# A change to a kernel

A Trainium2 kernel in raw Bass. Each change is traced through the code before it is run; then its result is given, and at the end why.

## The inputs

From the reference program:

~~~python
D_MODEL = 1024
BATCH = 1
SEQ = 512
DEPTH = 1
MEM_LEN = 256
ATT_W = D_MODEL // 2
ATT_HD = 64
ATT_HEADS = ATT_W // ATT_HD
DILATED = ((128, 1), (512, 4), (2048, 16))
BLK = 128
ML_W = D_MODEL // 2
ML_HEADS = 4
ML_HD = ML_W // ML_HEADS
CHUNK = 128
CONV_K = 4
MIX_W = ATT_W + ML_W
SPLITS = [ATT_W, 2 * ATT_W, 3 * ATT_W, 3 * ATT_W + 2 * ML_W, 3 * ATT_W + 3 * ML_W, 3 * ATT_W + 4 * ML_W]
W_IN = 3 * ATT_W + 4 * ML_W + 2 * ML_HEADS
XA_HEADS = 4
XA_HD = D_MODEL // XA_HEADS
D_FF = ((8 * D_MODEL // 3 + 255) // 256) * 256
REL_BUCKETS = 32
REL_MAX_DIST = 2048
ALPHA = (2 * DEPTH) ** 0.25
BETA = (8 * DEPTH) ** -0.25
LN_EPS = 1e-5
NEG = -1e30
kernel_name = 'hymba_dilated_mlstm_macaron_deepnorm'
_drawn_inputs = setup_inputs
def setup_inputs(seed: int = 0) -> dict:
    key = jax.random.key(seed)
    ks = jax.random.split(key, 20)
    f32 = jnp.float32
    nrm = lambda k, shape, scale: jax.random.normal(k, shape, f32) * scale
    return {
        'x': nrm(ks[0], (BATCH, SEQ, D_MODEL), 1.0),
        'mem': nrm(ks[1], (BATCH, MEM_LEN, D_MODEL), 1.0),
        'rel_bias': nrm(ks[2], (REL_BUCKETS, ATT_HEADS), 0.1),
        'ln_g': 1.0 + nrm(ks[3], (DEPTH, 4, D_MODEL), 0.02),
        'ln_b': nrm(ks[4], (DEPTH, 4, D_MODEL), 0.02),
        'ffn_w_gate': nrm(ks[5], (DEPTH, 2, D_MODEL, D_FF), D_MODEL ** -0.5),
        'ffn_w_up': nrm(ks[6], (DEPTH, 2, D_MODEL, D_FF), D_MODEL ** -0.5),
        'ffn_w_down': nrm(ks[7], (DEPTH, 2, D_FF, D_MODEL), BETA * D_FF ** -0.5),
        'w_in': nrm(ks[8], (DEPTH, D_MODEL, W_IN), D_MODEL ** -0.5),
        'conv_w': nrm(ks[9], (DEPTH, CONV_K, 2 * ML_W), CONV_K ** -0.5),
        'conv_b': nrm(ks[10], (DEPTH, 2 * ML_W), 0.02),
        'ig_bias': nrm(ks[11], (DEPTH, ML_HEADS), 0.1),
        'fg_bias': jnp.linspace(3.0, 6.0, ML_HEADS, dtype=f32)[None] + nrm(ks[12], (DEPTH, ML_HEADS), 0.1),
        'ml_norm_g': 1.0 + nrm(ks[13], (DEPTH, ML_W), 0.02),
        'w_out': nrm(ks[14], (DEPTH, MIX_W, D_MODEL), BETA * MIX_W ** -0.5),
        'xq_w': nrm(ks[15], (DEPTH, D_MODEL, D_MODEL), D_MODEL ** -0.5),
        'xkv_w': nrm(ks[16], (DEPTH, D_MODEL, 2 * D_MODEL), D_MODEL ** -0.5),
        'xo_w': nrm(ks[17], (DEPTH, D_MODEL, D_MODEL), BETA * D_MODEL ** -0.5),
    }
def setup_inputs(seed=0):
    import zlib
    import numpy as np
    out = dict(_drawn_inputs(seed))
    spreads = {}
    factors = {'rel_bias': 8.0, 'conv_b': 8.0, 'ig_bias': 8.0, 'ml_norm_g': 8.0}
    for name, (base, spread) in spreads.items():
        noise = np.random.default_rng([zlib.crc32(name.encode()), seed]).standard_normal(out[name].shape)
        drawn = base * np.exp(spread * noise) if base else spread * noise
        out[name] = __import__('jax').numpy.asarray(drawn.astype(out[name].dtype))
    for name, factor in factors.items():
        out[name] = (out[name] * factor).astype(out[name].dtype)
    return out
~~~

## The kernel

This version passes the check below. Parts that the changes do not touch are left out, as marked.

~~~python
import math
from contextlib import ExitStack
import concourse.bass as bass
from concourse import mybir
F32 = mybir.dt.float32
F32R = mybir.dt.float32r
ALU = mybir.AluOpType
ACT = mybir.ActivationFunctionType
AXX = mybir.AxisListType.X
P = 128
LN_EPS = 1e-5
ALPHA = 2 ** 0.25
RAW = 3
SPL = 6
# ... lines 15 to 23 left out
        self.eng, self.sem, self.base, self.k = eng, sem, 0, 0
# ... lines 25 to 36 left out
def macaron_layer(nc, x, mem_cols, ln_g, ln_b, units, gate_cols, ig_bias, fg_bias, ml_g,
                  bias_by_key, lnm, conv_cols, g_rows, out):
    S, D = x.shape[1], x.shape[2]
    KT = D // P
# ... lines 41 to 43 left out
    AH = bias_by_key.shape[0]
    AW = D // 2
    HD = AW // AH
    PAIRS = AH // 2
    MH = ig_bias.shape[1]
    MW = D // 2
    XH = 4
    XSCALE = (D // XH) ** -0.5
    CK = conv_cols.shape[1] // KT - 1
    GW = 32 + MH
    NA = AH * NB
    NX = XH * NB
    assert (S, D, MB, MW // MH, KT, HD, CK) == (512, 1024, 2, P, 8, 64, 4)
    assert FT % 3 == 1 and (FT - TAIL) % SPL == 0 and SPL == 2 * RAW
    U_F1 = KT - 4
    U_VA = U_F1 + 3 * FT
    U_QK = U_VA + 4
    U_C0 = U_QK + 2 * PAIRS
    U_VM = U_C0 + 2
    U_C1 = U_VM + 4
    U_OM = U_C1 + 2
    U_C2 = U_OM + 4
    U_XK = U_C2 + 4
    U_WO = U_XK + KT
    U_XV = U_WO + KT
    U_XQ = U_XV + KT
    U_XO = U_XQ + KT
    U_F2 = U_XO + KT
    U_END = U_F2 + 3 * FT
# ... lines 73 to 78 stand in the diff
    G_C0 = G_QK + 2 * PAIRS
    G_VM = G_C0 + 2
    G_C1 = G_VM + NB
    G_OM = G_C1 + 2
    G_C2 = G_OM + NB
    G_CONV = [G_C0, G_C0 + 1, G_C1, G_C1 + 1, G_C2, G_C2 + 1, G_C2 + 2, G_C2 + 3]
    def evacuated(g):
        return g + 1 if g < G_QK else g + 1 - 2 * PAIRS
    ctx = ExitStack()
    with ctx:
        KB = 1024
        start = -(-nc.sbuf_base // 64) * 64
        size = (nc.sbuf_usable_end - start) // 64 * 64 - 64
        ctx.enter_context(nc.sbuf_tensor("slab", [P, (size + start - nc.sbuf_base) // 4], F32))
        cursor = [start]
        def at(name, shape, offset, dt=F32):
            return nc.alloc_sbuf_tensor_at(name, shape, dt, offset=offset)
        def sb(name, shape, dt=F32):
            n = 4
            for s in shape[1:]:
                n *= s
            t = at(name, shape, cursor[0], dt)
            cursor[0] += -(-n // 32) * 32
            assert cursor[0] <= start + size, "SBUF is full"
            return t
        xn = sb("xn", [P, NB, D])
        whi = [sb(f"whi{s}", [P, D], F32R) for s in range(SPL)]
        wlo = [sb(f"wlo{s}", [P, D], F32R) for s in range(SPL)]
        raw = [sb(f"raw{s}", [P, D]) for s in range(RAW)]
# ... lines 108 to 112 left out
        nmax = sb("nmax", [P, NA])
        rsum = sb("rsum", [P, NA])
        rinv = sb("rinv", [P, NA])
# ... lines 116 to 145 left out
        xth = [at("xth0", [P, KT, S], ar, F32R), at("xth1", [P, KT, S], ar + 32 * KB, F32R),
               at("xth2", [P, KT, S], ar, F32R), at("xth3", [P, KT, S], XTF[1], F32R)]
        xtl = [at("xtl0", [P, KT, S], ar + 16 * KB, F32R), at("xtl1", [P, KT, S], ar + 48 * KB, F32R),
# ... lines 149 to 179 left out
        ps = [ctx.enter_context(nc.psum_tensor(f"ps{b}", [P, 512], F32)) for b in range(8)]
        def sem(name):
            return ctx.enter_context(nc.semaphore(name))
        x_in = [sem(f"x_in{b}") for b in range(NB)]
        raw_in = [sem(f"raw_in{s}") for s in range(RAW)]
        wb_in = [sem(f"wb_in{s}") for s in range(2)]
        small_in = sem("small_in")
        mem_in = sem("mem_in")
        gb_in = sem("gb_in")
        wb_ready = sem("wb_ready")
        row_out = sem("row_out")
        pool_ok = sem("pool_ok")
        pool_step = sem("pool_step")
        hi_done = sem("hi_done")
        lo_done = sem("lo_done")
        unit_used = sem("unit_used")
        hhi_done = sem("hhi_done")
        hlo_done = sem("hlo_done")
        wg_hi_done = sem("wg_hi_done")
        wg_done = sem("wg_done")
        eg_ready = sem("eg_ready")
        h_done = sem("h_done")
        grp_done = sem("grp_done")
        acc_done = sem("acc_done")
        mean_done = sem("mean_done")
        rstd_done = sem("rstd_done")
        ln_done = sem("ln_done")
        out_ready = sem("out_ready")
# ... lines 208 to 213 stand in the diff
        kl_zeroed = sem("kl_zeroed")
        grow_ready = sem("grow_ready")
        f_ready = sem("f_ready")
        ig_done = sem("ig_done")
        fabs_done = sem("fabs_done")
        flog_done = sem("flog_done")
        rows_done = sem("rows_done")
        g_out = sem("g_out")
        gsp_in = sem("gsp_in")
        gcol_ready = sem("gcol_ready")
        acol_done = sem("acol_done")
        emin_done = sem("emin_done")
        lg_ready = sem("lg_ready")
        lg_done = sem("lg_done")
        nmax_done = sem("nmax_done")
        p_done = sem("p_done")
        tr_done = sem("tr_done")
        pt_done = sem("pt_done")
        pv_done = sem("pv_done")
        o_done = sem("o_done")
        ot_done = sem("ot_done")
        mt_ev = sem("mt_ev")
        conv_y = sem("conv_y")
        conv_tanh_done = sem("conv_tanh_done")
        conv_out = sem("conv_out")
        om_done = sem("om_done")
        gdiag_done = sem("gdiag_done")
        e_done = sem("e_done")
# ... lines 242 to 264 left out
        def _(sp):
            def load(c, i=None):
                if i is not None or c >= RAW:
                    sp.wait_ge(lo_done, lin(c - RAW + 1, SPL, i))
                src = units[c] if i is None else units[bass.ds(c + i * SPL, 1)].rearrange("a p c -> (a p) c")
                sp.dma_start(raw[c % RAW][:, :], src).then_inc(raw_in[c % RAW], 16)
# ... lines 271 to 275 left out
            for b in range(NB):
                for h in range(2):
                    c = slice(h * 512, h * 512 + 512)
# ... lines 279 to 282 left out
        def _(pool):
# ... lines 284 to 302 left out
            pool.wait_ge(unit_used, U_VA)
            pool.wait_ge(pool_ok, 2)
            for s in range(2):
                for e in range(2):
                    other = slice(HD - e * HD, P - e * HD)
# ... lines 308 to 326 left out
            pool.wait_ge(lg_done, NA)
            pool.dma_start(gsp[:, :, :], g_rows.partition_broadcast(P)).then_inc(gsp_in, 16)
            pool.wait_ge(gsp_in, 16)
            pool.wait_ge(tr_done, NA)
# ... lines 331 to 333 left out
            pool.wait_ge(pv_done, NA)
# ... lines 335 to 341 left out
        def _(pe):
            mm = nc.tensor.matmul
            def need(u, i=None):
                pe.wait_ge(lo_done, lin(u + 1, SPL, i))
            def three(dst, lh, ll, rh, rl, start, stop):
                mm(dst, lh, rh, start=start, stop=False)
                mm(dst, lh, rl, start=False, stop=False)
                return mm(dst, ll, rh, start=False, stop=stop)
            def cols_part(u, dst, xh, xl, k0, k1, rows=slice(None), used=True):
                s = u % SPL
                for k in range(k0, k1):
                    last = three(dst, whi[s][:, k * P:(k + 1) * P], wlo[s][:, k * P:(k + 1) * P],
                                 xh[:, k, rows], xl[:, k, rows], k == 0, k == KT - 1)
                if k1 == KT and used:
                    last.then_inc(unit_used, 1)
            def transpose_rows(n, b):
                pe.wait_ge(ln_done, NB * (n - 1) + b + 1)
                for k in range(KT):
                    last = nc.tensor.transpose(ps[2 * b + k // 4][:, (k % 4) * P:(k % 4 + 1) * P],
                                               xn[:, b, k * P:(k + 1) * P], ident[:, :])
                last.then_inc(xtr_done, 1)
            def ffn_up(n):
                u0, xh, xl = U_FFN[n], xth[3 * n], xtl[3 * n]
                def tile(f, i=None):
                    bank = 2 * (f % 3)
                    if i is not None or n or f >= 3:
                        pe.wait_ge(h_done, lin(FT * n + f - 2, 3, i))
                    need(u0 + 2 * f, i)
                    cols_part(u0 + 2 * f, ps[bank][:, :], xh, xl, 0, KT)
# ... lines 371 to 382 stand in the diff
                        pe.wait_ge(xlo_done, NB * 2 + 2 * half + 2)
                        rows = slice(half * 256, half * 256 + 256)
                        for u in range(4):
                            if half == 0:
                                need(u0 + u)
                            cols_part(u0 + u, ps[u][:, rows], xh, xl, 0, KT, rows, half == 1)
                            if half == 0 and u in (1, 2):
                                transpose_rows(3 * n, u + 1)
                tile(2)
                with pe.Fori(1, FT // 3) as i:
                    for f in range(3):
                        tile(f, i)
                tile(FT - 1)
            def product(n, k, b, start, stop, halves=(0, 1)):
                u0, nk, h0 = DOWN[n]
                u, s = u0 + k, (h0 + k) % SPL
                for half in halves:
                    c = slice(half * 512, half * 512 + 512)
                    last = three(ps[2 * b + half][:, :], hhi[s][:, b * P:(b + 1) * P],
                                 hlo[s][:, b * P:(b + 1) * P], whi[u % SPL][:, c], wlo[u % SPL][:, c],
                                 start, stop)
                return last
            def need_both(n, k, i=None):
                need(DOWN[n][0] + k, i)
                pe.wait_ge(hlo_done, lin(DOWN[n][2] + k + 1, SPL, i))
            def open_block(n, b, k0=0, k1=TAIL, used=False):
                for k in range(k0, k1):
                    if b == 3:
                        need_both(n, k)
                    last = product(n, k, b, k == 0, False)
                    if used:
                        last.then_inc(unit_used, 1)
            def down(n, order, first):
                nk = DOWN[n][1]
                def k_tile(k, i=None):
# ... lines 418 to 423 left out
                    last.then_inc(unit_used, 1)
# ... lines 425 to 434 left out
                for b in range(NB):
                    for half in range(2):
                        end = b == NB - 1 and half == 1
                        for k in range(nk - TAIL, nk):
                            if b == 0 and half == 0:
                                need_both(n, k)
                            last = product(n, k, b, False, k == nk - 1, (half,))
                            if end:
                                last.then_inc(unit_used, 1)
                        if not end:
                            last.then_inc(acc_done, 1)
                    if n < 3 and b in (1, 2):
                        transpose_rows(n + 1, b - 1)
            def rows_block(u0, b, dst, xh, xl):
                for t in range(4):
                    if b == 0:
                        need(u0 + t)
                    s = (u0 + t) % SPL
                    for kk in range(2):
                        k = 2 * t + kk
                        last = three(dst, xh[:, k, b * P:(b + 1) * P], xl[:, k, b * P:(b + 1) * P],
                                     whi[s][:, kk * 512:(kk + 1) * 512], wlo[s][:, kk * 512:(kk + 1) * 512],
                                     k == 0, k == KT - 1)
                    if b == NB - 1:
                        last.then_inc(unit_used, 1)
                if b < NB - 1:
                    last.then_inc(grp_done, 1)
            def warm(count):
# ... lines 463 to 469 stand in the diff
            for b in range(NB):
                if b in (1, 2):
                    transpose_rows(1, b + 1)
                pe.wait_ge(xlo_done, b + 1)
                rows_block(U_VA, b, ps[2 * b][:, :], xh, xl)
            pe.wait_ge(wg_done, 1)
            for k in range(KT):
                last = three(ps[1][0:GW, :], wg_hi[:, k, :], wg_lo[:, k, :], xh[:, k, :], xl[:, k, :], k == 0, k == KT - 1)
            last.then_inc(grow_ready, 1)
            def bank_free(g):
                p, t = divmod(g - 2 - G_QK, 2)
                if g < G_QK + 2:
                    pe.wait_ge(pj_ev, NB)
                elif p < PAIRS:
                    pe.wait_ge(head_hi_done, 6 * p + (2, 6)[t])
                    pe.wait_ge(head_lo_done, 4 * p + (2, 4)[t])
                else:
                    pe.wait_ge(pj_ev, evacuated(g - 2))
            def project(u, g, k0=0, k1=KT):
                if k0 == 0:
                    need(u)
                    bank_free(g)
                cols_part(u, ps[6 + g % 2][:, :], xh, xl, k0, k1)
            project(U_QK, G_QK)
            project(U_QK + 1, G_QK + 1)
            def gate_columns():
                pe.wait_ge(rows_done, 1)
# ... lines 497 to 501 left out
            def logits(n):
                h, i = divmod(n, NB)
                p, e = divmod(h, 2)
                if i == 0:
                    pe.wait_ge(head_hi_done, 6 * p + 4 + 2 * e)
                    pe.wait_ge(head_lo_done, 4 * p + 3 + e)
                if n == 0:
                    pe.wait_ge(kl_zeroed, 4)
                if n == 1:
                    pe.wait_ge(ig_done, 1)
                if n >= 2:
                    pe.wait_ge(lg_done, n - 1)
                w = (i + 1) * P
                q = qs[p % 2][e][:, i * P:w]
                mm(ps[n % 2][:, 0:w], q, kh[p % 2][e][:, 0:w], start=True, stop=False)
                mm(ps[n % 2][:, 0:w], q, kl[p % 2][e][:, 0:w], start=False, stop=True).then_inc(lg_ready, 1)
# ... lines 518 to 523 left out
                for j in range(n % NB + 1):
                    last = nc.tensor.transpose(ps[2 + n % 2][:, j * P:(j + 1) * P],
                                               lg[n % 3][:, j * P:(j + 1) * P], ident[:, :])
                last.then_inc(tr_done, 1)
            def values(n):
                h, i = divmod(n, NB)
                pe.wait_ge(pt_done, n + 1)
                if n == 1:
                    pe.wait_ge(acol_done, 1)
                    pe.wait_ge(emin_done, 1)
                if n >= 2:
                    pe.wait_ge(o_done, n - 1)
                for j in range(i + 1):
                    last = mm(ps[4 + n % 2][:, 0:HD], pt[n % PTS][:, j * P:(j + 1) * P],
                              va[:, j, h * HD:(h + 1) * HD], start=j == 0, stop=j == i)
                last.then_inc(pv_done, 1)
            def transpose_o(t):
                if t < PAIRS:
                    pe.wait_ge(o_done, 2 * NB * (t + 1))
                    pe.wait_ge(pt_done, min(8 * t + 10, NA))
                else:
                    pe.wait_ge(hn_done, t - PAIRS + 1)
                if t:
                    pe.wait_ge(mt_ev, t)
                o = ob[t % 2 if t < PAIRS else t - PAIRS]
                for i in range(NB):
                    last = nc.tensor.transpose(ps[3][:, i * P:(i + 1) * P], o[:, i, :], ident[:, :])
                last.then_inc(ot_done, 1)
# ... lines 552 to 575 stand in the diff
            for b in range(3):
                attention(NA + b)
                rows_group(U_VM, G_VM, b)
            transpose_o(PAIRS - 1)
            rows_group(U_VM, G_VM, 3)
            def kq(h, j):
                s = NB * h + j
                if j == 0:
                    pe.wait_ge(conv_out, 2 * h + 2)
                if s < 2:
                    pe.wait_ge(lg_done, NA)
                else:
                    pe.wait_ge(st_done, s - 1)
                mm(ps[j % 2][:, 0:S - j * P], qk[(2 * h + 1) % 4][:, j * P:(j + 1) * P],
                   qk[(2 * h) % 4][:, j * P:S], start=True, stop=True).then_inc(kq_done, 1)
            def numerators(h):
                pe.wait_ge(st_done, NB * (h + 1))
                if h == 0:
                    pe.wait_ge(pj_ev, evacuated(G_VM + NB - 1))
                    pe.wait_ge(pool_ok, 2)
                    pe.wait_ge(o_done, NA)
                else:
                    pe.wait_ge(fin1_done, h)
                for i in range(NB):
                    c = 256 * (i % 2)
                    for j in range(i + 1):
                        slot = (NA + NB * h + j) % PTS
                        last = mm(ps[4 + i // 2][:, c:c + P + 1], pt[slot][:, (i - j) * P:(i - j + 1) * P],
                                  vx[:, j, h, :], start=j == 0, stop=j == i)
                last.then_inc(mpv_done, 1)
            def mem_key(t):
# ... lines 607 to 609 left out
                elif t >= 2:
                    pe.wait_ge(xk_ev, t - 1)
                need(U_XK + t)
                cols_part(U_XK + t, ps[6 + t % 2][:, 0:MB * P], mth, mtl, 0, KT)
            for h in range(MH):
                kq(h, 0)
                kq(h, 1)
                if h == 0:
                    project(U_C1, G_C1)
                elif h == 1:
                    project(U_C2, G_C2)
                elif h == 3:
# ... lines 622 to 624 left out
                if h == 0:
                    project(U_C1 + 1, G_C1 + 1)
                    rows_group(U_OM, G_OM, 0)
                elif h == 1:
                    project(U_C2 + 1, G_C2 + 1)
                elif h == 3:
# ... lines 631 to 635 left out
                elif h == 1:
                    project(U_C2 + 2, G_C2 + 2)
                    project(U_C2 + 3, G_C2 + 3)
                elif h == 2:
# ... lines 640 to 642 left out
            for h in range(MH - 1):
                mem_key(5 + h)
                transpose_o(PAIRS + h)
            def first(b):
                if b == 3:
                    pe.wait_ge(xk_ev, KT)
                elif b == 0:
                    pe.wait_ge(st_done, NB * MH)
                elif b == 2:
# ... lines 652 to 657 left out
            for k in range(KT):
# ... lines 659 to 661 left out
                need(u)
                for b in range(MB):
                    for half in range(2):
                        c = slice(half * 512, half * 512 + 512)
                        last = three(ps[2 * b + half][:, :], mth[:, k, b * P:(b + 1) * P],
                                     mtl[:, k, b * P:(b + 1) * P], whi[u % SPL][:, c], wlo[u % SPL][:, c],
                                     k == 0, k == KT - 1)
                last.then_inc(unit_used, 1)
            def query(t, k0=0, k1=KT):
                if k0 == 0:
                    if t >= 2:
                        pe.wait_ge(xq_ev, t - 1)
                    need(U_XQ + t)
                cols_part(U_XQ + t, ps[6 + t % 2][:, :], xth[2], xtl[2], k0, k1)
# ... lines 676 to 678 left out
            for n in range(NX + 4):
# ... lines 680 to 690 left out
                elif n == NX - NB:
# ... lines 692 to 694 left out
                if n < NX:
                    h, i = divmod(n, NB)
# ... lines 697 to 702 left out
                    for c in range(2):
                        last = mm(ps[n % 2][:, 0:MB * P], qx[(2 * h + c) % 4][:, i * P:(i + 1) * P],
                                  km[:, 2 * h + c, :], start=c == 0, stop=c == 1)
                    last.then_inc(xl_ready, 1)
                if n >= 6 and (n - 6) % NB < 2:
                    h, c = divmod(n - 6, NB)
# ... lines 709 to 712 left out
                    for b in range(MB):
                        last = mm(ps[4 + c][:, :], vmem[:, b, (2 * h + c) * P:(2 * h + c + 1) * P],
# ... lines 715 to 719 left out
                elif n < NX:
# ... lines 721 to 724 left out
                elif n == NX:
                    pe.wait_ge(xe_done, NX)
                    open_block(2, 0, 0, 2)
                elif n == NX + 1:
# ... lines 729 to 733 left out
        def _(act):
# ... lines 735 to 737 left out
            def split(c, i=None):
                if c >= U_END:
                    return
                act.wait_ge(raw_in[c % RAW], lin(16 * (c // RAW + 1), 16 * SPL // RAW, i))
                if i is not None or c >= SPL:
                    act.wait_ge(unit_used, lin(c - SPL + 1, SPL, i))
                fn(whi[c % SPL][:, :], raw[c % RAW][:, :], ACT.Copy).then_inc(hi_done, 1)
            def split_act(n, k, src, i=None):
                u0, nk, h0 = DOWN[n]
                if i is not None or k >= SPL:
                    act.wait_ge(unit_used, lin(u0 + k - SPL + 1, SPL, i))
                fn(hhi[(h0 + k) % SPL][:, :], src, ACT.Copy).then_inc(hhi_done, 1)
            def x_hi(n, b):
                act.wait_ge(xtr_done, NB * (n - 1) + b + 1)
                for h in range(2):
                    fn(xth[n][:, 4 * h:4 * h + 4, b * P:(b + 1) * P],
# ... lines 754 to 770 left out
            def ffn_up(n):
                u0 = U_FFN[n]
                act.preload_act_table_set("exp_and_others")
                def tile(f, i=None):
                    split(u0 + 2 * f + AHEAD, i)
                    act.wait_ge(unit_used, lin(u0 + 2 * f + 1, SPL, i) if n or f >= 2 or i is not None else KT)
# ... lines 777 to 824 left out
            def split_opening(k):
                act.wait_ge(raw_in[k % RAW], 16 * (k // RAW + 1))
                fn(xth[0][:, k, :], raw[k % RAW][:, 0:S], ACT.Copy).then_inc(xhi_done, 1)
                if k >= SPL:
                    act.wait_ge(unit_used, k - SPL + 1)
                fn(whi[k % SPL][:, 0:512], raw[k % RAW][:, S:], ACT.Copy).then_inc(hi_done, 1)
# ... lines 831 to 840 left out
            def va_block(b):
                ready = (grp_done, b + 1) if b < 3 else (unit_used, U_VA + 4)
# ... lines 843 to 854 left out
            def half(e):
                return slice(e * HD, e * HD + HD)
            def q_hi(p):
                act.wait_ge(unit_used, U_QK + 2 * p + 1)
                for e in range(2):
                    fn(qs[p % 2][e][half(e), :], ps[6 + G_QK % 2][half(e), :], ACT.Copy).then_inc(head_hi_done, 1)
            def k_hi(p, e):
                act.wait_ge(unit_used, U_QK + 2 * p + 2)
                for d in (e, 1 - e):
                    fn(kh[p % 2][e][half(d), :], ps[7 - G_QK % 2][half(e), :], ACT.Copy).then_inc(head_hi_done, 1)
            def conv_tile(t):
                if t >= 2:
                    act.wait_ge(conv_out, t - 1)
                evacuate(G_CONV[t], craw[t % 2][:, CK - 1:], unit_used, U_CONV[t] + 1)
            def conv_tanh(t):
                act.wait_ge(conv_y, t + 1)
                fn(craw[t % 2][:, CK - 1:], cy[t % 2][:, :], ACT.Tanh, scale=0.5).then_inc(conv_tanh_done, 1)
            split(U_QK + 4)
            q_hi(0)
            act.wait_ge(fabs_done, 1)
            step.link(fn(r_e[:, :], r_e[:, :], ACT.Exp, scale=-1.0))
            fn(r_e[:, :], r_e[:, :], ACT.Ln, bias=1.0).then_inc(flog_done, 1)
            split(U_QK + 5)
            k_hi(0, 0)
            k_hi(0, 1)
            act.preload_act_table_set("exp_and_others")
            def exp_min():
                act.wait_ge(gcol_ready, 1)
                act.wait_ge(acol_done, 1)
                fn(emin[:, :, :], ps[5][:, 16:32].rearrange("p (b c) -> p b c", b=NB), ACT.Exp)\
                    .then_inc(emin_done, 1)
            def probs(n):
                w = (n % NB + 1) * P
                act.wait_ge(nmax_done, n + 1)
                fn(lg[n % 3][:, 0:w], lg[n % 3][:, 0:w], ACT.Exp, bias=nmax[:, n:n + 1],
                   accum_out=rsum[:, n:n + 1]).then_inc(p_done, 1)
            def p_copy(n):
                w = (n % NB + 1) * P
                act.wait_ge(tr_done, n + 1)
                if n >= PTS:
                    act.wait_ge(pv_done, n - PTS + 1)
                fn(pt[n % PTS][:, 0:w], ps[2 + n % 2][:, 0:w], ACT.Copy).then_inc(pt_done, 1)
            def mt_copy(t):
# ... lines 898 to 918 stand in the diff
            conv_tile(1)
            p_copy(NA - 2)
            split(U_VM + 4)
            def vm_block(b):
                ready = (grp_done, 3 + b + 1) if b < 3 else (unit_used, U_VM + 4)
                evacuate(G_VM + b, vx[:, b, :, 0:P], *ready)
            def om_block(b):
                ready = (grp_done, 6 + b + 1) if b < 3 else (unit_used, U_OM + 4)
                evacuate(G_OM + b, om[:, b, :], *ready, func=ACT.Tanh, scale=0.5)
            act.wait_ge(pool_ok, 2)
            vm_block(0)
            p_copy(NA - 1)
            split(U_VM + 5)
            vm_block(1)
            conv_tanh(1)
            vm_block(2)
            mt_copy(PAIRS - 1)
            split(U_VM + 6)
            split(U_VM + 7)
            vm_block(3)
            def weights(h, j):
                s = NB * h + j
                if s == 0:
                    act.wait_ge(gsp_in, 16)
                    act.wait_ge(gdiag_done, 1)
                    act.wait_ge(acol_done, 1)
                if s >= 2:
                    act.wait_ge(st_done, s - 1)
# ... lines 947 to 958 left out
            def key_tile(t):
                act.wait_ge(unit_used, U_XK + t + 1)
# ... lines 961 to 964 left out
            conv_tile(2)
# ... lines 966 to 968 left out
            conv_tile(3)
# ... lines 970 to 982 left out
            conv_tile(4)
# ... lines 984 to 987 left out
            conv_tile(5)
            conv_tanh(5)
            split(U_C2 + 2 + AHEAD)
            conv_tile(6)
            split(U_C2 + 3 + AHEAD)
            conv_tile(7)
# ... lines 994 to 1017 left out
            for h in range(MH - 1):
                split(U_XK + 5 + h + AHEAD)
                key_tile(5 + h)
                mt_copy(PAIRS + h)
# ... lines 1022 to 1030 left out
            act.wait_ge(unit_used, U_XV + KT)
# ... lines 1032 to 1034 left out
            def query(t):
                act.wait_ge(unit_used, U_XQ + t + 1)
# ... lines 1037 to 1041 left out
            for n in range(NX + 5):
                if n % 2 == 0 and 2 <= n <= 12:
                    query(1 + n // 2)
                if 2 <= n < NX + 2:
                    h, i = divmod(n - 2, NB)
# ... lines 1047 to 1059 left out
                if n >= 7 and (n - 7) % NB < 2:
                    h, c = divmod(n - 7, NB)
# ... lines 1062 to 1071 left out
        def _(dve):
            v = nc.vector
            step = Steps(dve, v_step)
            def split(c, i=None):
                if c >= U_END:
                    return
                dve.wait_ge(hi_done, lin(c + 1, SPL, i))
                v.tensor_tensor(wlo[c % SPL][:, :], raw[c % RAW][:, :], whi[c % SPL][:, :].bitcast(F32),
                                ALU.subtract).then_inc(lo_done, 1)
            def split_act(n, k, src, i=None):
# ... lines 1082 to 1084 left out
                v.tensor_tensor(hlo[s][:, :], src, hhi[s][:, :].bitcast(F32), ALU.subtract).then_inc(hlo_done, 1)
            def x_lo(n, b):
                for h in range(2):
                    dve.wait_ge(xhi_done, KT + 2 * (NB * (n - 1) + b) + h + 1)
                    blk = (slice(None), slice(4 * h, 4 * h + 4), slice(b * P, (b + 1) * P))
                    last = v.tensor_tensor(xtl[n][blk], ps[2 * b + h][:, :].rearrange("p (k c) -> p k c", k=4),
                                           xth[n][blk].bitcast(F32), ALU.subtract)
                last.then_inc(xlo_done, 1)
            def norm(n, b):
                for h in range(2):
                    if b < NB - 1 or h == 0:
                        dve.wait_ge(acc_done, (2 * NB - 1) * n + 2 * b + h + 1)
                    else:
                        dve.wait_ge(unit_used, DOWN[n][0] + DOWN[n][1])
# ... lines 1099 to 1114 left out
                else:
                    for h in range(2):
                        c = slice(h * 512, h * 512 + 512)
# ... lines 1118 to 1124 left out
            def ffn_up(n):
                u0 = U_FFN[n]
                def tile(f, i=None):
# ... lines 1128 to 1133 left out
                    dve.wait_ge(unit_used, lin(u0 + 2 * f + 2, SPL, i) if n or f or i is not None else KT)
# ... lines 1135 to 1139 left out
                if n == 0:
                    dve.wait_ge(wg_hi_done, 1)
                    v.tensor_tensor(wg_lo[:, :, :], wg_raw[:, :, :], wg_hi[:, :, :].bitcast(F32), ALU.subtract)\
# ... lines 1143 to 1155 left out
                        split(u0 + k + AHEAD, i)
                        split_h(n, k + 3, i)
                split_h(n, FT - 1)
                tail(3 * n)
            def mt_down(n):
                split(DOWN[n][0] + AHEAD)
                split(DOWN[n][0] + 1 + AHEAD)
                for k in range(4, KT):
                    split_mt(n, k)
                    if k < 6:
                        split(DOWN[n][0] + k - 2 + AHEAD)
                tail(n)
            def tail(n):
                ut = DOWN[n][0] + DOWN[n][1] - TAIL
                split(ut + AHEAD)
                norm(n, 0)
                split(ut + AHEAD + 1)
                norm(n, 1)
                if n < 3:
                    x_lo(n + 1, 0)
                norm(n, 2)
                if n < 3:
                    x_lo(n + 1, 1)
                split(ut + AHEAD + 2)
                split(ut + AHEAD + 3)
                norm(n, 3)
                if n < 3:
                    x_lo(n + 1, 2)
# ... lines 1184 to 1190 stand in the diff
            ffn_up(0)
            ffn_down(0)
            split(U_VA + 4)
            split(U_VA + 5)
            x_lo(1, 3)
            split(U_VA + 6)
            split(U_VA + 7)
            def half(e):
                return slice(e * HD, e * HD + HD)
            def q_lo(p):
                for e in range(2):
                    dve.wait_ge(head_hi_done, 6 * p + 1 + e)
                    v.tensor_tensor(qs[p % 2][e][half(1 - e), :], ps[6 + G_QK % 2][half(e), :],
                                    qs[p % 2][e][half(e), :].bitcast(F32), ALU.subtract).then_inc(head_lo_done, 1)
            def k_lo(p, e):
                dve.wait_ge(head_hi_done, 6 * p + 4 + 2 * e)
                v.tensor_tensor(kl[p % 2][e][half(e), :], ps[7 - G_QK % 2][half(e), :],
                                kh[p % 2][e][half(e), :].bitcast(F32), ALU.subtract).then_inc(head_lo_done, 1)
            for s in range(2):
                step.link(v.memset(craw[s][:, 0:CK - 1], 0.0))
            step.link(v.memset(r_one[:, :], 1.0))
            split(U_QK + 4)
            dve.wait_ge(f_ready, 1)
            step.link(v.tensor_scalar(r_f[:, :], r_f[:, :], gbias[:, 1:2], None, ALU.add))
            v.scalar_tensor_tensor(out=r_e[:, :], in0=r_f[:, :], scalar=-1.0, in1=r_f[:, :],
                                   op0=ALU.mult, op1=ALU.max).then_inc(fabs_done, 1)
            v.tensor_scalar(r_ig[:, :], ps[1][0:MH, :], gbias[:, 0:1], None, ALU.add).then_inc(ig_done, 1)
            q_lo(0)
            dve.wait_ge(flog_done, 1)
            step.link(v.scalar_tensor_tensor(out=r_f[:, :], in0=r_f[:, :], scalar=0.0, in1=r_e[:, :],
                                             op0=ALU.min, op1=ALU.subtract))
            step.link(v.tensor_tensor_scan(r_sum[:, :], r_one[:, :], r_f[:, :], 0.0, ALU.mult, ALU.add))
            dve.wait_ge(ig_done, 1)
            step.link(v.tensor_tensor(r_a[:, :], r_ig[:, :], r_sum[:, :], ALU.subtract))
            step.link(v.tensor_tensor_scan(grow[:, :], r_a[:, :], r_a[:, :], 0.0, ALU.max, ALU.max))
            v.scalar_tensor_tensor(out=r_f[:, :], in0=r_sum[:, :], scalar=-1.0, in1=grow[:, :],
                                   op0=ALU.mult, op1=ALU.subtract).then_inc(rows_done, 1)
            split(U_QK + 5)
            k_lo(0, 0)
            k_lo(0, 1)
            def logits(n):
                h, i = divmod(n, NB)
                w = (i + 1) * P
                dve.wait_ge(lg_ready, n + 1)
                if i == 0:
                    dve.wait_ge(wb_ready, h + 1)
                if n >= 3:
                    dve.wait_ge(tr_done, n - 2)
                v.scalar_tensor_tensor(out=lg[n % 3][:, 0:w], in0=ps[n % 2][:, 0:w], scalar=HD ** -0.5,
                                       in1=wb[h % 2][:, S - w:S], op0=ALU.mult, op1=ALU.add).then_inc(lg_done, 1)
                dve.wait_ge(lg_done, n + 1)
                v.tensor_reduce(nmax[:, n:n + 1], lg[n % 3][:, 0:w], AXX, ALU.max, negate=True).then_inc(nmax_done, 1)
            def divide(n):
                h, i = divmod(n, NB)
                p = h // 2
                dve.wait_ge(pv_done, n + 1)
                if n % 8 == 0 and p >= 2:
                    dve.wait_ge(ot_done, p - 1)
                step.link(v.reciprocal(rinv[:, n:n + 1], rsum[:, n:n + 1]))
                v.tensor_scalar(ob[p % 2][:, i, (h % 2) * HD:(h % 2 + 1) * HD], ps[4 + n % 2][:, 0:HD],
                                rinv[:, n:n + 1], None, ALU.mult).then_inc(o_done, 1)
            def conv(t):
                c = t // 2 + MH * (t % 2)
                y, r = cy[t % 2], craw[t % 2]
                dve.wait_ge(pj_ev, evacuated(G_CONV[t]))
                step.link(v.tensor_scalar(y[:, :], r[:, 0:S], ccol[:, c:c + 1],
                                          ccol[:, CK * KT + c:CK * KT + c + 1], ALU.mult, ALU.add))
                for j in range(1, CK):
                    last = v.scalar_tensor_tensor(out=y[:, :], in0=r[:, j:j + S], scalar=ccol[:, KT * j + c:KT * j + c + 1],
                                                  in1=y[:, :], op0=ALU.mult, op1=ALU.add)
                    if j < CK - 1:
                        step.link(last)
                last.then_inc(conv_y, 1)
            def silu(t):
                y, e = cy[t % 2], craw[t % 2][:, CK - 1:]
                dve.wait_ge(conv_tanh_done, t + 1)
                if t >= 4:
                    dve.wait_ge(kq_done, NB * (t // 2 - 1))
# ... lines 1269 to 1281 stand in the diff
                    dve.wait_ge(gcol_ready, 1)
                    v.tensor_copy(acol[:, :, :], ps[5][:, 0:16].rearrange("p (b c) -> p b c", b=NB))\
# ... lines 1284 to 1289 stand in the diff
            silu(0)
            conv(1)
            split(U_VM + 4)
            divide(NA - 2)
            split(U_VM + 5)
            divide(NA - 1)
            silu(1)
            split(U_VM + 6)
            split(U_VM + 7)
            def sigmoid_om(b):
                dve.wait_ge(pj_ev, evacuated(G_OM + b))
                v.tensor_scalar(om[:, b, :], om[:, b, :], 1.0, 0.5, ALU.add, ALU.mult).then_inc(om_done, 1)
            def weigh(h, j):
                s = NB * h + j
                w = S - j * P
                dve.wait_ge(kq_done, s + 1)
                dve.wait_ge(e_done, s + 1)
                if s < PTS:
                    dve.wait_ge(pv_done, NA + s - PTS + 1)
                else:
                    dve.wait_ge(mpv_done, (s - PTS) // NB + 1)
                v.scalar_tensor_tensor(out=pt[(NA + s) % PTS][:, 0:w], in0=ps[j % 2][:, 0:w], scalar=float(P) ** -0.5 / 4,
                                       in1=ew[j % 2][:, 0:w], op0=ALU.mult, op1=ALU.mult).then_inc(st_done, 1)
            def gated(h):
                dve.wait_ge(mpv_done, h + 1)
                if h == 0:
                    dve.wait_ge(emin_done, 1)
                    dve.wait_ge(om_done, NB)
                if h >= 2:
                    dve.wait_ge(unit_used, U_XK)
# ... lines 1320 to 1348 left out
            def head_norm(h):
# ... lines 1350 to 1352 left out
                for i in range(NB):
                    step.inc(v.tensor_scalar(o[:, i, :], o[:, i, :], hmv[:, h, i, 0:1], hrs[:, h, i:i + 1],
                                             ALU.subtract, ALU.mult))
# ... lines 1356 to 1358 left out
            def mem_lo(b):
                dve.wait_ge(mhi_done, b + 1)
                rows = slice(4 * b, 4 * b + 4)
                v.tensor_tensor(mtl[:, rows, :], memn[:, rows, :], mth[:, rows, :].bitcast(F32), ALU.subtract)\
# ... lines 1363 to 1468 left out
def kernel(**inputs):
# ... lines 1470 to 1480 left out
    def cols(m, t):
# ... lines 1482 to 1487 left out
    def ffn(n, first):
        g, u, d = a['ffn_w_gate'][0, n], a['ffn_w_up'][0, n], a['ffn_w_down'][0, n]
        return [cols(m, f) for f in range(first, g.shape[1] // P) for m in (g, u)] + rows(d)
# ... lines 1491 to 1495 left out
    for t in range(att // P):
        units += [cols(w_in, t), cols(w_in, att // P + t)]
    def conv_pair(h):
        return [cols(w_in, 3 * att // P + h), cols(w_in, 4 * att // P + h)]
    units += conv_pair(0) + rows4(5 * att) + conv_pair(1) + rows4(6 * att) + conv_pair(2) + conv_pair(3)
    units += [cols(xkv, t) for t in range(dim // P)] + rows(a['w_out'][0]) + rows(xkv[:, dim:])
    units += [cols(a['xq_w'][0], t) for t in range(dim // P)] + rows(a['xo_w'][0]) + ffn(1, 0)
# ... lines 1503 to 1522 left out
~~~

## The check

Each version is built for the chip and then run in the instruction-level simulator with its race detector on. The run must end, and the outputs must be finite and agree with the reference within bounds. A version can fail by a data race, a semaphore race, a deadlock, NaN or inf, wrong values, a read of memory that it has not written, or a refusal by the build. The simulator fills memory that was never written with NaN and refuses most reads of bytes that still belong to an earlier tile.

## Change 1, to the kernel above

~~~diff
--- before.py
+++ after.py
@@ -73,6 +73,7 @@
     U_FFN = [U_F1, U_F2]
     assert units.shape[0] == U_END and U_END % SPL == 0
     SPLIT_STEPS = [9, 10, 12, 13]
+    LEAD = 2
     DOWN = [(U_F1 + 2 * FT, FT, 0), (U_WO, KT, FT), (U_XO, KT, FT + KT), (U_F2 + 2 * FT, FT, FT + 2 * KT)]
     U_CONV = [U_C0, U_C0 + 1, U_C1, U_C1 + 1, U_C2, U_C2 + 1, U_C2 + 2, U_C2 + 3]
     G_QK = NB
@@ -208,6 +209,7 @@
         xtr_done = sem("xtr_done")
         xhi_done = sem("xhi_done")
         xlo_done = sem("xlo_done")
+        first_lo_done = sem("first_lo_done")
         pj_ev = sem("pj_ev")
         head_hi_done = sem("head_hi_done")
         head_lo_done = sem("head_lo_done")
@@ -371,12 +373,23 @@
                     need(u0 + 2 * f + 1, i)
                     cols_part(u0 + 2 * f + 1, ps[bank + 1][:, :], xh, xl, 0, KT)
                 if n == 0:
-                    for k in range(KT):
+                    cols = [slice(u * P, (u + 1) * P) for u in range(4)]
+                    pe.wait_ge(hi_done, 1)
+                    for u in range(4):
+                        mm(ps[u][:, :], whi[0][:, cols[u]], xh[:, 0, :], start=True, stop=False)
+                    pe.wait_ge(first_lo_done, 1)
+                    for u in range(4):
+                        mm(ps[u][:, :], whi[0][:, cols[u]], xl[:, 0, :], start=False, stop=False)
+                    need(0)
+                    for u in range(4):
+                        last = mm(ps[u][:, :], wlo[0][:, cols[u]], xh[:, 0, :], start=False, stop=False)
+                    last.then_inc(unit_used, 1)
+                    for k in range(1, KT):
                         need(k)
                         for u in range(4):
                             cols = slice(u * P, (u + 1) * P)
                             last = three(ps[u][:, :], whi[k % SPL][:, cols], wlo[k % SPL][:, cols],
-                                         xh[:, k, :], xl[:, k, :], k == 0, k == KT - 1)
+                                         xh[:, k, :], xl[:, k, :], False, k == KT - 1)
                         last.then_inc(unit_used, 1)
                 else:
                     for half in range(2):
@@ -463,7 +476,7 @@
                 for _ in range(count):
                     mm(ps[7][:, 0:P], ident[:, :], ident[:, :], start=True, stop=True)
             pe.wait_ge(pool_ok, 1)
-            warm(14)
+            warm(9)
             ffn_up(0)
             down(0, (3, 1, 2, 0), lambda b: pe.wait_ge(h_done, {3: 1, 1: FT - 2, 2: FT - 1, 0: FT}[b]))
             xh, xl = xth[1], xtl[1]
@@ -552,24 +565,20 @@
             def attention(n):
                 if 2 <= n < NA + 2:
                     transpose_p(n - 2)
-                if n < NA and n % 8:
+                if n < NA:
                     logits(n)
                 if 3 <= n < NA + 3:
                     values(n - 3)
-                if n < NA and n % 8 == 0:
-                    logits(n)
+            project(U_QK + 2, G_QK + 2, 0, 2 * LEAD)
             for n in range(NA):
-                q = 2 + n // 4
-                quarter = (U_QK + q, G_QK + q, 2 * (n % 4), 2 * (n % 4) + 2)
-                if n % 8 == 0:
-                    project(*quarter)
+                t, k = divmod(n + LEAD, 4)
                 attention(n)
                 if n % 8 == 4 and n >= 12:
                     transpose_o((n - 12) // 8)
                 if n == 2:
                     gate_columns()
-                if n % 8:
-                    project(*quarter)
+                if n + LEAD < NA:
+                    project(U_QK + 2 + t, G_QK + 2 + t, 2 * k, 2 * k + 2)
             def rows_group(u0, g, b):
                 bank_free(g + b)
                 rows_block(u0, b, ps[6 + (g + b) % 2][:, :], xh, xl)
@@ -898,21 +907,20 @@
                 act.wait_ge(ot_done, t + 1)
                 fn(mt[1][:, t * S:(t + 1) * S], ps[3][:, :], ACT.Copy).then_inc(mt_ev, 1)
             for n in range(NA):
-                if n % 8 == 4 and n < NA - 4:
-                    q_hi(n // 8 + 1)
-                elif n % 8 == 0 and n:
-                    k_hi(n // 8, 0)
-                elif n == NA - 4:
-                    conv_tile(0)
                 if n >= 2:
                     p_copy(n - 2)
-                if n % 8 == 1 and n > 1:
-                    k_hi(n // 8, 1)
                 if n % 8 == 4 and n >= 12:
                     mt_copy((n - 12) // 8)
                 probs(n)
                 if n == 2:
                     exp_min()
+                p, m = divmod(n + LEAD, 8)
+                if m == 4 and p < PAIRS - 1:
+                    q_hi(p + 1)
+                elif m < 2 and 0 < p < PAIRS:
+                    k_hi(p, m)
+                elif n == NA - 4 - LEAD:
+                    conv_tile(0)
                 if n % 4 == 2:
                     split(U_QK + 2 + n // 4 + AHEAD)
             conv_tanh(0)
@@ -1184,7 +1192,9 @@
             step.link(v.memset(eps_col[:, :], LN_EPS))
             for k in range(KT):
                 dve.wait_ge(xhi_done, k + 1)
-                v.tensor_tensor(xtl[0][:, k, :], raw[k % RAW][:, 0:S], xth[0][:, k, :].bitcast(F32), ALU.subtract)
+                last = v.tensor_tensor(xtl[0][:, k, :], raw[k % RAW][:, 0:S], xth[0][:, k, :].bitcast(F32), ALU.subtract)
+                if k == 0:
+                    last.then_inc(first_lo_done, 1)
                 dve.wait_ge(hi_done, k + 1)
                 v.tensor_tensor(wlo[k % SPL][:, 0:512], raw[k % RAW][:, S:], whi[k % SPL][:, 0:512].bitcast(F32),
                                 ALU.subtract).then_inc(lo_done, 1)
@@ -1269,13 +1279,7 @@
                 v.scalar_tensor_tensor(out=qk[t % 4][:, :], in0=e, scalar=1.0, in1=y[:, :],
                                        op0=ALU.add, op1=ALU.mult).then_inc(conv_out, 1)
             for n in range(NA):
-                if n % 8 == 0 and n:
-                    k_lo(n // 8, 0)
                 logits(n)
-                if n % 8 == 1 and n > 1:
-                    k_lo(n // 8, 1)
-                elif n % 8 == 4 and n < NA - 4:
-                    q_lo(n // 8 + 1)
                 if n >= 3:
                     divide(n - 3)
                 if n == 2:
@@ -1284,6 +1288,11 @@
                         .then_inc(acol_done, 1)
                 if n % 4 == 2:
                     split(U_QK + 2 + n // 4 + AHEAD)
+                p, m = divmod(n + LEAD, 8)
+                if m == 4 and p < PAIRS - 1:
+                    q_lo(p + 1)
+                elif m < 2 and 0 < p < PAIRS:
+                    k_lo(p, m)
                 if n == 29:
                     conv(0)
             divide(NA - 3)
~~~

### Trace

1. Hunks in order.
 - `LEAD = 2`: a Python constant.
 - `first_lo_done`: a new semaphore.
 - PE opening: k = 0 is peeled into three passes over ps[0..3], with waits on hi_done, first_lo_done and lo_done. The loop starts at k = 1 with start False.
 - `warm(14)` becomes `warm(9)`, on ps[7].
 - PE attention: logits always precede values. Projection slices (banks ps[6], ps[7]) run two iterations earlier, with a pre-loop slice 0..4.
 - ACT loop: q_hi, k_hi and conv_tile(0) move to after probs, keyed on n + LEAD.
 - DVE opening: the k = 0 xtl write increments first_lo_done.
 - DVE loop: q_lo and k_lo move to after the split, keyed on n + LEAD.

2. Opening, first pass. PE waits `pe.wait_ge(hi_done, 1)` and reads whi[0][:, 0:512] and xth[0][:, 0, :]. ACT's split_opening(0) writes xth first (xhi_done), then whi with `.then_inc(hi_done, 1)`. Does hi_done cover the xth write, which increments a different semaphore? The Trainium skill's PSUM page states that the ScalarE queue is strict FIFO, and an engine-attached increment fires on completion. The passing x_lo relies on the same property for VectorE: its two writes are published by one increment on the last. The later ACT increment therefore covers the earlier ACT write.

3. Second and third pass. xl[:, 0, :] is written by DVE at k = 0, with first_lo_done going to 1 on that very instruction; PE waits for 1. wlo[0] is covered by need(0), lo_done >= 1. DVE waits xhi_done 1 and hi_done 1, neither of which needs PE, so there is no cycle. Concurrent writes, such as those to xth[0][:, 1, :], xtl[0][:, 1, :] and whi[1], are disjoint from the reads. Slot 0 is next written by split_opening(6), which waits unit_used >= 1; that increment sits on the last k = 0 matmul.

4. Accumulation. Each bank u gets one start=True matmul, then hi·lo and lo·hi with start False, then seven k tiles, with stop at k = 7. The four open groups are in four different banks, so one first_mm cannot clear another's bits. The sums have the same 24 terms per bank. unit_used rises 1 + 7 = 8, as before. `cols` is a list in the peeled part and is rebound to a slice inside the loop, after the list's last use. The operands keep the dtypes and shapes used by three().

5. Warm-up: nothing waits on the ps[7] matmuls, and fewer of them change only timing.

6. Projection coverage. Pre-loop: unit U_QK+2, slices 0..4. n = 0: t = 0, k = 2, slices 4..6. n = 1: slices 6..8, unit done. n = 2: t = 1, k = 0, starts U_QK+3. n = 13: t = 3, k = 3 finishes U_QK+5. n = 29: t = 7, k = 3 finishes U_QK+9 = U_C0+1. n = 30 and 31 issue nothing. Every unit gets slices 0..8 once, in order, with need and bank_free at k0 = 0.

7. Does bank_free release a bank before its readers finish, or wait on something later?
 - G_QK+2 before the loop: head_hi 2, head_lo 2, from q_hi(0) and q_lo(0), both before their loops. Those need f_ready, downstream of grow_ready, which PE issued earlier.
 - G_QK+3 at n = 2: 6 and 4, both before the loops.
 - G_QK+4 at n = 6: 8 and 6, from q_hi(1) and q_lo(1) at n = 2.
 - G_QK+5 at n = 10: 12 and 8, from k(1,1) at n = 7.
 - G_QK+6 at n = 14: 14 and 10, from q(2) at n = 10.
 - G_QK+8 at n = 22: 20 and 14, from q(3) at n = 18.
 - G_QK+9 at n = 26: 24 and 16, from k(3,1) at n = 23.
 The thresholds name exactly the previous occupant's readers, and each comes three or more iterations earlier.

8. ACT schedule. n + 2 = 4 gives q_hi(1) at n = 2, waiting unit_used U_QK+3, raised by PE at n = 1. n = 6, 7 give k_hi(1, 0) and (1, 1), waiting U_QK+4, raised at n = 5. n = 10, 18 give q_hi(2), q_hi(3); n = 14, 15 and 22, 23 give the remaining k_hi. n = 26 has p = 3, m = 4, which fails p < 3, so conv_tile(0) runs, waiting U_C0+1, raised at n = 25. n = 30, 31 have p = 4 and are excluded. The order of head_hi increments is the old one: 2, 4, 6, 8, 10, and so on.

9. Could n = 2 form a cycle? ACT: p_copy(0), probs(2), exp_min (gcol_ready, acol_done), q_hi(1), split(U_QK+2+AHEAD). DVE: logits(2), acol copy, the same split (hi_done from ACT), q_lo(1). PE: transpose_p(0), logits(2), gate_columns, project. ACT waits on PE's gate_columns and DVE's acol; DVE's split waits on ACT, whose path there needs no q_lo. At n = 6, DVE's split waits on ACT's split after k_hi(1, 0), which needs PE n = 5 only. The moved blocks hold no reverse wait.

10. logits(8) now precedes values(5). It needs head_hi 10 and head_lo 7, produced at n = 6 on both engines. DVE's n = 6 needs divide(3), hence pv_done 4 from PE n = 6. logits(12) needs 12 and 8, from n = 7; DVE n = 7 needs pv_done 5 from PE n = 7. None waits for values(5). The same distances hold at 16 and 24.

11. Are parity buffers overwritten early? q(2) writes qs[0] at n = 10, when pair 0's last logits is n = 7; ACT has passed probs(10) and DVE logits(10), both downstream of lg_ready 8. k(2, ·) writes kh[0], kl[0] at n = 14 and 15. q(3) and k(3, ·) write parity 1 at n = 18, 22, 23, after pair 1's last logits, 15. The margin shrank by two iterations and remains positive.

12. PSUM readers: q_lo(e) waits 6p+1+e, so DVE reads 64 partitions ACT has finished while ACT reads the other half, in different quadrants. k_lo(e) waits for both copies of that half. The moves alter neither.

13. Splits: U_QK+6 is first needed by PE at n = 14, far after its split around n = 2 (lead constant's line left out). transpose_o and mt_copy keep their places. conv(0) at n = 29 waits pj_ev, raised at ACT n = 26. conv_tile(1) waits U_C0+2, raised at n = 29. Address aliasing of qs[1] and craw lies in omitted lines and supports no finding.

14. Forecast: no fault follows from the printed lines. The riskiest new access is PE's read of xth[0][:, 0, :] after hi_done alone, closed by the whi activation carrying `.then_inc(hi_done, 1)` behind the xth write on ACT's in-order queue. The version should pass.

Verdict before the run: it passes the check (chance of passing: 90 in 100).

### Result

The version passed the check.

## Why change 1 passed

A near version deadlocked:

~~~text
DeadlockException: Deadlock detected!
simulate(): machine quiescent with 12 timeline(s) still parked — deadlock:
  Core 0: DVE waits for ACT, ACT waits for DVE.
  The program has branches, so an instruction said to be still to come may never run.
  Core 0: DVE is stuck at I-6385 (TensorTensor, kernel.py:1213): head_hi_done (Sem136) is 6 and must be >= 7. ACT I-5002 (Activation, kernel.py:746) would add 1, but comes 1 instruction after I-5000, where ACT is stuck; 17 more instructions would add to it.
[cut]
~~~

From that version to this one:

~~~diff
--- before.py
+++ after.py
@@ -1283,9 +1283,4 @@
                 if n >= 3:
                     divide(n - 3)
-                p, m = divmod(n + LEAD, 8)
-                if m == 4 and p < PAIRS - 1:
-                    q_lo(p + 1)
-                elif m < 2 and 0 < p < PAIRS:
-                    k_lo(p, m)
                 if n == 2:
                     dve.wait_ge(gcol_ready, 1)
@@ -1294,4 +1289,9 @@
                 if n % 4 == 2:
                     split(U_QK + 2 + n // 4 + AHEAD)
+                p, m = divmod(n + LEAD, 8)
+                if m == 4 and p < PAIRS - 1:
+                    q_lo(p + 1)
+                elif m < 2 and 0 < p < PAIRS:
+                    k_lo(p, m)
                 if n == 29:
                     conv(0)
~~~

The easiest place to break is iteration n = 2. There `divmod(n + LEAD, 8)` gives p = 0, m = 4, so the moved `q_hi(1)` and `q_lo(1)` run in the iteration that also does the gate columns.

ACT runs `exp_min()` first, with `act.wait_ge(acol_done, 1)`, and then `q_hi(1)`. DVE raises `acol_done` with the `v.tensor_copy(acol...)` under `if n == 2`. In this version that copy and the split precede `q_lo(1)`, which waits for `head_hi_done` 6·1+1 = 7. DVE's split needs ACT's split, after `q_hi(1)`, but no ACT step up to there needs `q_lo(1)`. The order closes.

The near version differs only in having the q_lo/k_lo block above the copy. DVE then stops with `head_hi_done` at 6, needing 7, while ACT's I-5002 would add the increment but sits behind I-5000. I-5000 is likely `exp_min`'s activation, since the message says ACT waits for DVE but prints no semaphore for it. 18 increments remain, I-5002 and 17 more, matching 24 − 6.

The old kernel was protected by running `q_hi(1)` and `q_lo(1)` at n = 4, after both gate steps. The deciding rule comes from code and message: each engine's program order plus semaphore waits must be acyclic.

The trace in hindsight. Step 9 decided it: it lists the n = 2 order on ACT, DVE and PE, with the acol copy before `q_lo(1)`, the very order whose reversal deadlocked.

Step 7 has a false clause, "Those need f_ready": `q_hi(0)` waits only for `unit_used` U_QK+1 and precedes `act.wait_ge(fabs_done, 1)`; only `q_lo(0)` sits behind DVE's `f_ready` wait. Its thresholds recount correctly, but its closing "three or more iterations earlier" does not hold for G_QK+2, whose wait and readers all come before the loops.

Step 7's link from f_ready to grow_ready, and step 13's split distance and aliasing, rest on left-out lines. The pass settles those doubts for the simulator, not for a chip.

To carry over. When paired work on two engines moves to an earlier loop iteration, list each engine's other one-off waits in that iteration, and check that the engine whose half the other waits for does not itself wait, ahead of that half, for something the other issues only after its own half of the moved pair.
